# Turning the attention queries of head groups 1 to 3 through a DRAM bounce and a VectorE block transpose instead of TensorE

A Trainium2 kernel in raw Bass, reviewed for correctness before it was run.

## The reference

~~~python
import jax
import jax.numpy as jnp
from jax import lax
import numpy as np
D_MODEL = 2048
BATCH = 1
SEQ = 256
DEPTH = 1
GDN_HEAD_DIM = 128
GDN_HEADS = D_MODEL // GDN_HEAD_DIM
GDN_WIDTH = GDN_HEADS * GDN_HEAD_DIM
CONV_K = 4
CHUNK = 64
SWA_HEAD_DIM = 64
SWA_Q_HEADS = D_MODEL // SWA_HEAD_DIM
SWA_KV_HEADS = SWA_Q_HEADS // 8
SWA_Q_WIDTH = SWA_Q_HEADS * SWA_HEAD_DIM
SWA_KV_WIDTH = SWA_KV_HEADS * SWA_HEAD_DIM
WINDOW = 128
N_BRANCH = 2
D_FF = 4 * D_MODEL
PROJ_SIZES = (3 * GDN_WIDTH, GDN_WIDTH, GDN_HEADS, GDN_HEADS, SWA_Q_WIDTH, SWA_KV_WIDTH, SWA_KV_WIDTH, N_BRANCH * D_MODEL)
D_IN = 3 * GDN_WIDTH + GDN_WIDTH + 2 * GDN_HEADS + SWA_Q_WIDTH + 2 * SWA_KV_WIDTH + N_BRANCH * D_MODEL
NORM_EPS = 1e-6
kernel_name = "hybrid_gdn_swa_gated_parallel_trunk"
def rms_norm(x, gain):
    xf = x.astype(jnp.float32)
    y = xf * lax.rsqrt(jnp.mean(xf * xf, axis=-1, keepdims=True) + NORM_EPS)
    return (y * gain.astype(jnp.float32)).astype(x.dtype)
def l2_normalize(x):
    xf = x.astype(jnp.float32)
    return xf * lax.rsqrt(jnp.sum(xf * xf, axis=-1, keepdims=True) + NORM_EPS)
def causal_depthwise_conv(x, w):
    return lax.conv_general_dilated(
        x, w[:, None, :].astype(x.dtype), window_strides=(1,), padding=[(w.shape[0] - 1, 0)],
        dimension_numbers=("NWC", "WIO", "NWC"), feature_group_count=x.shape[-1])
def alibi_slopes(n_heads):
    return 2.0 ** (-8.0 * jnp.arange(1, n_heads + 1, dtype=jnp.float32) / n_heads)
def gated_delta_rule(q, k, v, g, beta):
    B, T, H, Dk = q.shape
    Dv = v.shape[-1]
    N = T // CHUNK
    f32 = jnp.float32
    def to_chunks(t):
        return t.astype(f32).reshape(B, N, CHUNK, H, -1).transpose(0, 3, 1, 2, 4)
    q = to_chunks(q) * (Dk ** -0.5)
    k = to_chunks(k)
    v = to_chunks(v)
    g = to_chunks(g[..., None])[..., 0]
    beta = to_chunks(beta[..., None])
    decay = jnp.cumsum(g, axis=-1)
    idx = jnp.arange(CHUNK)
    causal = idx[:, None] >= idx[None, :]
    strict = idx[:, None] > idx[None, :]
    gamma = jnp.exp(jnp.where(causal, decay[..., :, None] - decay[..., None, :], -jnp.inf))
    k_beta = k * beta
    a_low = jnp.where(strict, jnp.einsum("bhnid,bhnjd->bhnij", k_beta, k) * gamma, 0.0)
    rhs = jnp.concatenate([v * beta, k_beta * jnp.exp(decay)[..., None]], axis=-1)
    sol = lax.linalg.triangular_solve(a_low + jnp.eye(CHUNK, dtype=f32), rhs,
                                      left_side=True, lower=True, unit_diagonal=True)
    u, w = sol[..., :Dv], sol[..., Dv:]
    qk = jnp.einsum("bhnid,bhnjd->bhnij", q, k) * gamma
    q_dec = q * jnp.exp(decay)[..., None]
    k_dec = k * jnp.exp(decay[..., -1:] - decay)[..., None]
    chunk_decay = jnp.exp(decay[..., -1])
    def step(state, inp):
        qk_n, q_n, w_n, u_n, k_n, d_n = inp
        v_new = u_n - jnp.einsum("bhcd,bhde->bhce", w_n, state)
        o_n = jnp.einsum("bhcd,bhde->bhce", q_n, state) + jnp.einsum("bhij,bhje->bhie", qk_n, v_new)
        state = state * d_n[..., None, None] + jnp.einsum("bhcd,bhce->bhde", k_n, v_new)
        return state, o_n
    xs = tuple(jnp.moveaxis(t, 2, 0) for t in (qk, q_dec, w, u, k_dec, chunk_decay))
    _, o = lax.scan(step, jnp.zeros((B, H, Dk, Dv), f32), xs)
    return o.transpose(1, 0, 3, 2, 4).reshape(B, T, H, Dv)
def gdn_branch(qkv, z, b_logit, a_logit, conv_w, a_log, dt_bias, norm_g):
    B, T, _ = qkv.shape
    f32 = jnp.float32
    qkv_c = jax.nn.silu(causal_depthwise_conv(qkv, conv_w))
    q, k, v = jnp.split(qkv_c, 3, axis=-1)
    def heads(t):
        return t.reshape(B, T, GDN_HEADS, GDN_HEAD_DIM)
    q = l2_normalize(heads(q))
    k = l2_normalize(heads(k))
    beta = jax.nn.sigmoid(b_logit.astype(f32))
    g = -jnp.exp(a_log.astype(f32)) * jax.nn.softplus(a_logit.astype(f32) + dt_bias.astype(f32))
    o = gated_delta_rule(q, k, heads(v), g, beta)
    o = rms_norm(o, norm_g) * jax.nn.silu(heads(z).astype(f32))
    return o.reshape(B, T, GDN_WIDTH).astype(qkv.dtype)
def sliding_window_gqa(q, k, v, sinks):
    B, T, _ = q.shape
    NB = T // WINDOW
    G = SWA_Q_HEADS // SWA_KV_HEADS
    f32 = jnp.float32
    qb = q.reshape(B, NB, WINDOW, SWA_KV_HEADS, G, SWA_HEAD_DIM)
    def band(t):
        tb = t.reshape(B, NB, WINDOW, SWA_KV_HEADS, SWA_HEAD_DIM)
        prev = jnp.pad(tb, ((0, 0), (1, 0), (0, 0), (0, 0), (0, 0)))[:, :-1]
        return jnp.concatenate([prev, tb], axis=2)
    kb, vb = band(k), band(v)
    scores = jnp.einsum("bnqkgd,bnskd->bnkgqs", qb, kb).astype(f32) * (SWA_HEAD_DIM ** -0.5)
    qi = jnp.arange(WINDOW)[:, None]
    sj = jnp.arange(2 * WINDOW)[None, :]
    dist = qi + WINDOW - sj
    in_window = (dist >= 0) & (dist < WINDOW)
    after_start = (jnp.arange(NB)[:, None, None] > 0) | (sj >= WINDOW)[None]
    valid = in_window[None] & after_start
    slopes = alibi_slopes(SWA_Q_HEADS).reshape(SWA_KV_HEADS, G)
    bias = -slopes[:, :, None, None] * dist.astype(f32)
    scores = jnp.where(valid[None, :, None, None], scores + bias, -jnp.inf)
    sink = sinks.astype(f32).reshape(SWA_KV_HEADS, G)[:, :, None, None]
    m = jnp.maximum(scores.max(axis=-1, keepdims=True), sink)
    p = jnp.exp(scores - m)
    probs = (p / (p.sum(axis=-1, keepdims=True) + jnp.exp(sink - m))).astype(v.dtype)
    o = jnp.einsum("bnkgqs,bnskd->bnqkgd", probs, vb)
    return o.reshape(B, T, SWA_Q_WIDTH)
def setup_inputs(seed: int = 0) -> dict:
    key = jax.random.key(seed)
    ks = jax.random.split(key, 16)
    f32 = jnp.float32
    nrm = lambda k, shape, scale: jax.random.normal(k, shape, f32) * scale
    dt = jnp.exp(jax.random.uniform(ks[5], (DEPTH, GDN_HEADS), f32, np.log(1e-3), np.log(1e-1)))
    return {
        "x": jax.random.normal(ks[0], (BATCH, SEQ, D_MODEL), f32),
        "norm1_g": 1.0 + nrm(ks[1], (DEPTH, D_MODEL), 0.02),
        "w_in": nrm(ks[2], (DEPTH, D_MODEL, D_IN), D_MODEL ** -0.5),
        "conv_w": nrm(ks[3], (DEPTH, CONV_K, 3 * GDN_WIDTH), CONV_K ** -0.5),
        "a_log": jnp.log(jax.random.uniform(ks[4], (DEPTH, GDN_HEADS), f32, 1.0, 16.0)),
        "dt_bias": dt + jnp.log(-jnp.expm1(-dt)),
        "gdn_norm_g": 1.0 + nrm(ks[6], (DEPTH, GDN_HEAD_DIM), 0.02),
        "attn_sinks": nrm(ks[7], (DEPTH, SWA_Q_HEADS), 0.5),
        "w_branch_gdn": nrm(ks[8], (DEPTH, GDN_WIDTH, D_MODEL), GDN_WIDTH ** -0.5),
        "w_branch_swa": nrm(ks[9], (DEPTH, SWA_Q_WIDTH, D_MODEL), SWA_Q_WIDTH ** -0.5),
        "w_out": nrm(ks[10], (DEPTH, D_MODEL, D_MODEL), D_MODEL ** -0.5),
        "norm2_g": 1.0 + nrm(ks[11], (DEPTH, D_MODEL), 0.02),
        "w_ff_up": nrm(ks[12], (DEPTH, D_MODEL, D_FF), D_MODEL ** -0.5),
        "w_ff_down": nrm(ks[13], (DEPTH, D_FF, D_MODEL), D_FF ** -0.5),
        "final_norm_g": 1.0 + nrm(ks[14], (D_MODEL,), 0.02),
    }
def reference(x, norm1_g, w_in, conv_w, a_log, dt_bias, gdn_norm_g, attn_sinks, w_branch_gdn,
              w_branch_swa, w_out, norm2_g, w_ff_up, w_ff_down, final_norm_g):
    split_points = [int(s) for s in np.cumsum(PROJ_SIZES)[:-1]]
    for l in range(DEPTH):
        h = rms_norm(x, norm1_g[l])
        proj = h @ w_in[l]
        qkv_g, z, b_logit, a_logit, q_s, k_s, v_s, gate_logits = jnp.split(proj, split_points, axis=-1)
        y_gdn = gdn_branch(qkv_g, z, b_logit, a_logit, conv_w[l], a_log[l], dt_bias[l],
                           gdn_norm_g[l]) @ w_branch_gdn[l]
        y_swa = sliding_window_gqa(q_s, k_s, v_s, attn_sinks[l]) @ w_branch_swa[l]
        gates = jax.nn.sigmoid(gate_logits.astype(jnp.float32)).astype(x.dtype)
        g_gdn, g_swa = jnp.split(gates, N_BRANCH, axis=-1)
        x = x + (g_gdn * y_gdn + g_swa * y_swa) @ w_out[l]
        h = rms_norm(x, norm2_g[l])
        x = x + jnp.square(jax.nn.relu(h @ w_ff_up[l])) @ w_ff_down[l]
    return rms_norm(x, final_norm_g)
_drawn_inputs = setup_inputs
def setup_inputs(seed=0):
    import zlib
    import numpy as np
    out = dict(_drawn_inputs(seed))
    spreads = {}
    factors = {'norm1_g': 4.347,
     'gdn_norm_g': 8.0,
     'attn_sinks': 142.203,
     'norm2_g': 12.745,
     'final_norm_g': 21.416}
    for name, (base, spread) in spreads.items():
        noise = np.random.default_rng([zlib.crc32(name.encode()), seed]).standard_normal(out[name].shape)
        drawn = base * np.exp(spread * noise) if base else spread * noise
        out[name] = jnp.asarray(drawn.astype(out[name].dtype))
    for name, factor in factors.items():
        out[name] = (out[name] * factor).astype(out[name].dtype)
    return out
~~~

## The kernel before

This version passed the check below.

Parts that the change does not touch are left out, as marked.

~~~python
from contextlib import ExitStack
import concourse.bass as bass
from concourse import mybir
import numpy as np
ALU = mybir.AluOpType
ACT = mybir.ActivationFunctionType
F32 = mybir.dt.float32
F32R = mybir.dt.float32r
U32 = mybir.dt.uint32
AX_X = mybir.AxisListType.X
P = 128
T = 256
NT = T // P
D = 2048
KT = D // P
DFF = 4 * D
NB = 512
HG = 4
NG = 4
C = 64
NCH = T // C
U = NT * HG
HQ = 8
CK = 2
CPO = KT // CK
RING = 4
AHEAD = 3
EPS = 1e-6
NEG = -3.0e38
LEVELS = 5
OUT_SWA = 4 * NG
OUT_MIX1 = OUT_SWA + 5
OUT_MIX2 = OUT_MIX1 + 8
OUT_WO = OUT_MIX2 + 8
OUT_FF = OUT_WO + 4
FF_UP, FF_DOWN = 8, 4
CH_FF = OUT_FF * CPO
CH_HALF = FF_UP * CPO + FF_DOWN * 2 * CPO
N_CHUNKS = CH_FF + 2 * CH_HALF
G, BETA, BHALF, K_OUT, K_DEC, DCOL, Q_OUT, CHDEC0, CHDEC1 = range(9)
M_AT, M_X, M_U, M_V, M_B0, M_B1, M_KQ = range(7)
ITEM_K, ITEM_Q, ITEM_V, ITEM_Z = range(4)
PE_ROWS, PE_KK, PE_KQ, PE_QT = -4, 19, 30, 58
PE_INV_V = (30, 35, 41, 46, 51)
PE_INV_U = (32, 37, 43, 48, 53)
PE_P1, PE_P2, PE_P3 = (None, 74, 85, 92), (69, 79, 89, 93), (70, 80, 90, None)
ACT_CONV = {ITEM_K: -35, ITEM_Q: -19, ITEM_V: -3}
ACT_TANH = {ITEM_K: -27, ITEM_Q: -9, ITEM_V: 5}
ACT_NSQ = {ITEM_K: -2, ITEM_Q: 11}
ACT_EXP, ACT_NORM, ACT_VB, ACT_Z, ACT_QT = -1, 1, 22, 33, 27
ACT_SOLVE = 24
ACT_VO = (32, 38, 43, 46)
ACT_OSQ = (41, 48)
DVE_CW, DVE_PAR = -38, -17
DVE_FRONT = {ITEM_K: -37, ITEM_Q: -25, ITEM_V: -9}
DVE_TAPS = {ITEM_K: (-36, -35, -34), ITEM_Q: (-19, -14, -12), ITEM_V: (-4, -3, -1)}
DVE_SILU = {ITEM_K: -17, ITEM_Q: -5, ITEM_V: 5}
DVE_BACK = {ITEM_K: -16, ITEM_Q: -3, ITEM_V: 8}
DVE_ROWS, DVE_NK, DVE_KK, DVE_EYE, DVE_KQM, DVE_NQ, DVE_Z = -4, 0, 6, 8, 10, 36, 33
DVE_W = (11, 13, 16, 18, 21)
DVE_INV = (12, 15, 17, 20, 22)
DVE_RH, DVE_O, DVE_S = (None, 35, 41, 45), (None, 36, 42, 46), (31, 36, 42, None)
DVE_OSUM, DVE_OSCALE, DVE_OT = 50, 51, 52
OG_AT = (86, 86, 86, 66)
SP_OUT, SP_BACK = (16, 23, 31), (18, 26, 33)
SP_K, SP_Q, SP_V, SP_O, SP_DIST = (0, 3), (5, 7), (14, 16), (36, 38), 4
STEPS, HALVES = 64, 128
PAIRS, QUADS = HQ // 2, HQ // 4
SWA_MIXED, SWA_TURN = (2, 18), (13, 29)
Q = 32
UP_T, UP_HI, UP_LO = range(0, 8), 10, 13
PAIR_T, PAIR_HI, PAIR_LO = range(0, 8), (10, 12), (12, 14)
BIAS, EXPS, PNORM = (2, 5, 18, 21), (4, 7, 20, 23), (8, 11, 24, 27)
OS_HI, OS_LO = (8, 24), (9, 25)
CUT, LAST_QUAD = (26, 10), 4 * (HQ // 4) - 1
SP_PROB = (14, 17)
def hybrid_trunk(nc, x, weights, w_ba, colp_d, rowp_d, masks_d, dist_d, fgain_d, out):
    with ExitStack() as ctx:
        def sb(name, shape, dt=F32, where=ctx):
            return where.enter_context(nc.sbuf_tensor(name, shape, dt))
        def sem(name):
            return ctx.enter_context(nc.semaphore(name))
        masks = sb("masks_sb", [P, 4 * P + 16 * C])
        colp = sb("colp_sb", [P, 48 * 4 + 2 * KT + 3])
        rowp = sb("rowp_sb", [P, 128])
# ... lines 86 to 92 left out
        hT_lo = sb("hT_lo", [P, KT, T], F32R)
        xres = sb("xres", [P, NT, D])
        kT = sb("kT", [P, 4, T])
        vs = sb("vs", [P, NT, 4 * C])
        with ExitStack() as first:
            wba = sb("wba", [P, 2 * NB], F32R, first)
        with ExitStack() as mixers:
            og_hi = sb("og_hi", [P, KT, T], F32R, mixers)
            og_lo = sb("og_lo", [P, KT, T], F32R, mixers)
            with ExitStack() as gdn:
# ... lines 103 to 111 left out
                S = sb("S", [P, HG, P], where=gdn)
# ... lines 113 to 116 left out
            with ExitStack() as swa:
                os_hi = sb("os_hi", [P, KT, T], F32R, swa)
                os_lo = sb("os_lo", [P, KT, T], F32R, swa)
                gb = sb("gb", [P, NT, NB], where=swa)
                qTs = sb("qTs", [P, 4, T], where=swa)
                dist = sb("dist_sb", [P, 4 * P], where=swa)
                sbuf_s = sb("sbuf_s", [P, 4, 3 * P], where=swa)
# ... lines 124 to 134 left out
            rbuf = sb("rbuf", [P, 2, NT, NB], where=mlp)
            nat = sb("nat", [P, NT, D], where=mlp)
            fgain = sb("fgain_sb", [P, D], where=mlp)
        acc = ctx.enter_context(nc.psum_tensor("acc", [P, 2, NT, NB], F32))
        J = ctx.enter_context(nc.psum_tensor("J", [P, 4, NB], F32))
        ident, tri, chunk_ones, ones = (masks[:, i * P:(i + 1) * P] for i in range(4))
        (tri64, eye64, upi, up, nlow1, nup1, *levels) = (
            masks[:, 4 * P + i * C:4 * P + (i + 1) * C] for i in range(16))
        up_level, low_level = levels[:LEVELS], levels[LEVELS:]
        fronts = [a[:, 12:16].rearrange("p a t -> p (a t)").bitcast(F32) for a in (og_hi, og_lo)]
        bounce = [nc.dram_tensor(f"bounce{i}", (P, NT * NB), F32, kind="Internal").ap() for i in range(2)]
        q_acc, q_tanh = (xres[:, t, KT * C:].rearrange("p (h t) -> p h t", h=HG) for t in range(NT))
        k_bounce, q_bounce, v_bounce, o_bounce = (
            nc.dram_tensor(f"{i}_bounce", (P, U * P), F32, kind="Internal").ap() for i in "kqvo")
        p_bounce = nc.dram_tensor("p_bounce", (P, 8 * P), F32, kind="Internal").ap()
        keyed_q = keyed[:].rearrange("k (r w t i) -> k w t r i", r=P // Q, w=4, t=NT)
        last_cut = prob32[:].rearrange("k (w n) -> k w n", w=4)
        k_rows, q_rows = (xres[:, t, 0:U * P] for t in range(NT))
        k_tanh, v_rows = k_rows.rearrange("p (h t) -> p h t", h=HG), fronts[1]
        o_turning = vb[:].rearrange("p t n -> p (t n)")
# ... lines 155 to 159 left out
        slopes, sinks = rowp[:, 64:96], rowp[:, 96:128]
        def row_scale(k, t):
            return stat[:, 16 + 2 * k + t:17 + 2 * k + t]
        Q_SCALE, GATE_SCALE = 3, 4
        RH = mats[:, M_B0].rearrange("p u c -> p (u c)")
        VO = mats[:, M_V].rearrange("p u c -> p (u c)")
# ... lines 166 to 204 left out
        def o_rows(g):
            return xres[:, 1, U * P:] if g < NG - 1 else rawg[:, ITEM_V].rearrange("p t n -> p (t n)")
        def mat(i):
            return mats[:, i]
        def s_new(hd):
            m, par = divmod(hd, 2)
            return J[:, 1, (2 + m) * P:(3 + m) * P] if par else J[:, 2, m * P:(m + 1) * P]
        def og_head(og, g, hd):
            return og[:, g * HG + hd].rearrange("p (c a j) -> p c a j", c=NCH, j=Q)
        def o_turned(g, m, par):
            return o_rows(g).rearrange("p (b a c m j) -> p b m c a j", b=2, a=2, c=NCH, m=2)[:, 1 - par, m]
        uq = zs2[:, 0:U * C].rearrange("p (u c) -> p u c", u=U)
        osq = [mat(i).rearrange("p (h a) c -> p h (a c)", h=HG) for i in (M_KQ, M_AT)]
        def by_parity(a):
            return a.rearrange("p (a b) c -> p b a c", b=2)
        level_out = J[:, 0:2, 0:U * C // 2].rearrange("p b (a c) -> p b a c", c=C)
        def scu(kind):
            return scg[:, kind * U:(kind + 1) * U]
        def wide(a, n):
            return a.unsqueeze(2).broadcast_to([a.shape[0], a.shape[1], n])
        def turned_up(p):
            return nat[:, p, NB:NB + 4 * T]
        def spare(t):
# ... lines 228 to 232 left out
        Y_DVE = (slice(0, NB // 2), slice(NB // 2, NB), slice(NB, 2 * NB), slice(3 * NB + NB // 2, 4 * NB))
        Y_ACT = (slice(2 * NB, 2 * NB + NB // 2), slice(2 * NB + NB // 2, 3 * NB + NB // 2))
        LAST = (slice(3 * NB, 3 * NB + NB // 2), slice(3 * NB + NB // 2, 4 * NB))
        X_COLS = (slice(0, NB // 2), slice(NB // 2, NB), *(slice(i * NB, (i + 1) * NB) for i in range(1, 4)))
# ... lines 237 to 261 left out
        qt_done, qt_copied = sem("qt_done"), sem("qt_copied")
        s_ready, p1_done, rh_done, p2_done, vo_done, vq_done, o_done, p3_done = (
            sem(n) for n in ("s_ready", "p1_done", "rh_done", "p2_done", "vo_done", "vq_done", "o_done", "p3_done"))
        osq_done, ossq_done, or_done, on_done, og_hi_done, og_lo_done = (
            sem(n) for n in ("osq_done", "ossq_done", "or_done", "on_done", "og_hi_done", "og_lo_done"))
        kv_a, kv_d, kv_T, kT_done, sq_a, sq_d = (sem(n) for n in ("kv_a", "kv_d", "kv_T", "kT_done", "sq_a", "sq_d"))
        dist_in, q_T, qT_a, qT_d = (sem(n) for n in ("dist_in", "q_T", "qT_a", "qT_d"))
        score_done, bias_done, pick_link, max_link, negm_done, exps_done = (
            sem(n) for n in ("score_done", "bias_done", "pick_link", "max_link", "negm_done", "exps_done"))
        p_T32, p_out, p_in = sem("p_T32"), sem("p_out"), sem("p_in")
        p_T, pT_copied, own_cut, prev_cut, pv_done, l_link, prob_done = (sem(n) for n in ("p_T", "pT_copied", "own_cut", "prev_cut", "pv_done", "l_link", "prob_done"))
        os_hi_done, os_lo_done = sem("os_hi_done"), sem("os_lo_done")
        gate_done, merged, merge_link = sem("gate_done"), sem("merged"), sem("merge_link")
        relu_done, relu_sq, up_T, act_hi_done, act_lo_done = (
            sem(n) for n in ("relu_done", "relu_sq", "up_T", "act_hi_done", "act_lo_done"))
        x_added, y_dve, y_act, y_out = sem("x_added"), sem("y_dve"), sem("y_act"), sem("y_out")
        half_used, half_added, nat_ready, nat_link = (sem(n) for n in ("half_used", "half_added", "nat_ready", "nat_link"))
        block = ctx.enter_context(nc.Block())
        @block.sync
        def _(sp):
            def x_part(n):
                cols = X_COLS[n]
                sp.dma_start(xres[:, :, cols], x[:, :, cols]).then_inc(x_in[n], 16)
            for c in range(2):
                x_part(c)
# ... lines 287 to 292 left out
            def front_write(k):
                w, n = divmod(k, 3)
                sp.wait_ge(rawg_done, 4 * w + n + 1)
                if k > 1:
                    sp.wait_ge(front_T, k - 1)
                sp.dma_start(bounce[k % 2], slot(n)).then_inc(front_out, 16)
            def front_read(k):
                sp.wait_ge(front_out, 16 * (k + 1))
# ... lines 301 to 305 left out
                for p in range(P // Q):
                    for t in range(NT):
                        sp.dma_start(fronts[k % 3 % 2][p * Q:(p + 1) * Q].rearrange("j (t q f) -> j t q f", t=NT, q=P // Q)[:, t],
                                     kept[:, p, t]).then_inc(front_in, 16)
            def quarters(dst, kept, done):
                for to in range(P // Q):
                    sp.dma_start(dst[to * Q:(to + 1) * Q].rearrange("i (r f) -> i r f", r=P // Q),
                                 kept.rearrange("(r i) (p f) -> i p r f", i=Q, p=P // Q)[:, to]).then_inc(done, 16)
            def turn_back(c, g):
                if c == SP_K[0]:
# ... lines 316 to 355 left out
                with sp.Fori(a, b) as q:
                    for i in range(RING):
                        sp.wait_ge(lo_ready, RING * q + (i - RING + 1))
                        sp.dma_start(raw[:, i], weights[bass.ds(RING * q + i, 1)].rearrange(
                            "a p n -> p (a n)")).then_inc(raw_in[i], 16)
            first_swa = OUT_MIX1 * CPO // RING
            groups(RING, RING * first_swa + SP_DIST)
            sp.wait_ge(og_lo_done, 2 * NG + 2)
            sp.dma_start(dist[:], dist_d).then_inc(dist_in, 16)
            def turn_probs(c):
                for n in range(LAST_QUAD):
                    if c == CPO * n + SP_PROB[0]:
                        sp.wait_ge(p_T32, n + 1)
                        sp.dma_start(p_bounce, prob32[:]).then_inc(p_out, 16)
                    if c == CPO * n + SP_PROB[1]:
                        sp.wait_ge(p_out, 16 * (n + 1))
                        if n:
                            sp.wait_ge(pv_done, n)
                        quarters(keyed, p_bounce, p_in)
            first_mixed, last_mixed = OUT_MIX1 * CPO, OUT_MIX2 * CPO + 2 * RING
            for c in range(RING * first_swa + SP_DIST, last_mixed):
                turn_probs(c - first_mixed)
                sp.wait_ge(lo_ready, c - RING + 1)
                sp.dma_start(raw[:, c % RING], weights[c]).then_inc(raw_in[c % RING], 16)
            stream(last_mixed // RING, OUT_FF * CPO // RING)
            sp.dma_start(fgain[:], fgain_d).then_inc(dist_in, 16)
            stream(OUT_FF * CPO // RING, N_CHUNKS // RING)
            for t in range(NT):
                for n, w in enumerate(Y_DVE):
                    sp.wait_ge(y_dve, len(Y_DVE) * t + n + 1)
                    sp.dma_start(out[:, t, w], nat[:, t, w]).then_inc(y_out, 16)
            sp.wait_ge(y_out, 16 * (len(Y_DVE) + len(Y_ACT)) * NT)
        @block.tensor
        def _(pe):
            mm, tr = nc.tensor.matmul, nc.tensor.transpose
            def product(par, t, aT_hi, aT_lo, c, k, first, last):
                kt = c * CK + k
                w, tok, o = slice(k * NB, (k + 1) * NB), slice(t * P, (t + 1) * P), acc[:, par, t]
                mm(o, aT_hi[:, kt, tok], w_hi[:, c % RING, w], start=first, stop=False)
                mm(o, aT_hi[:, kt, tok], w_lo[:, c % RING, w], start=False, stop=False)
# ... lines 396 to 490 left out
            def gdn_step(s, g):
# ... lines 492 to 519 left out
                for c in range(NCH):
# ... lines 521 to 544 left out
                    if s == PE_P3[c]:
# ... lines 546 to 552 left out
                        ins.then_inc(p3_done, 1)
            def turn_q(j):
                pe.wait_ge(sq_a, j + 1)
                pe.wait_ge(sq_d, j + 1)
                for m in range(HG):
                    for t in range(NT):
                        ins = tr(J[:, m, (2 + t) * P:(3 + t) * P],
                                 xres[:, t, j * NB + m * P:j * NB + (m + 1) * P], ident)
                ins.then_inc(q_T, 1)
            def values(n):
                j = n // QUADS
                if n < LAST_QUAD:
                    pe.wait_ge(p_in, 16 * (P // Q) * (n + 1))
                    pe.wait_ge(prev_cut, n + 1)
                pe.wait_ge(os_lo_done, min(n, LAST_QUAD - 1))
                at = 3 * P if n < LAST_QUAD else 2 * P
                for a in range(2):
# ... lines 570 to 582 left out
            def scores(n):
                j, q = divmod(n, QUADS)
                for a in range(2):
                    for pb in range(2):
                        r = slice(pb * C, pb * C + C)
                        mm(J[:, 2 * a + pb, 0:P], qTs[r, 2 * q + a, 0:P], kT[r, j, 0:P], start=True, stop=True)
                        ins = mm(J[:, 2 * a + pb, P:3 * P], qTs[r, 2 * q + a, P:T], kT[r, j], start=True, stop=True)
                ins.then_inc(score_done, 1)
            def turn_probs():
                for a in range(2):
                    for t in range(NT):
                        for pb in range(2):
                            ins = tr(J[:, 2 * t + a, pb * P:(pb + 1) * P], prob[:, 2 * a + pb, t * P:(t + 1) * P], ident)
                ins.then_inc(p_T, 1)
            def swa_step(h, j):
                if j == 0 and h == 0:
                    turn_q(0)
                for q in range(QUADS):
                    n = QUADS * j + q
                    if h == SWA_MIXED[q]:
                        pe.wait_ge(qT_a, j + 1)
                        pe.wait_ge(qT_d, j + 1)
                        if n > 1:
                            values(n - 2)
                        if n:
                            pe.wait_ge(bias_done, 2 * n)
                        scores(n)
                    if h == SWA_TURN[q]:
                        if n == LAST_QUAD:
                            pe.wait_ge(prob_done, 2 * n + 2)
                            pe.wait_ge(os_lo_done, n - 1)
                            turn_probs()
                        elif q == QUADS - 1:
                            pe.wait_ge(bias_done, 2 * n + 2)
                            pe.wait_ge(os_lo_done, n - 1)
                            turn_q(j + 1)
            def decay_step(h):
                if h == 19:
                    pe.wait_ge(params_in, 64)
                    pe.wait_ge(wba_ready, 2)
                    for kt in range(KT):
                        w = slice(kt * 64, (kt + 1) * 64)
                        o = J[0:64, 1, 0:T]
                        mm(o, wba[:, w], hT_hi[:, kt, :], start=(kt == 0), stop=False)
                        ins = mm(o, wba[:, w], hT_lo[:, kt, :], start=False, stop=(kt == KT - 1))
# ... lines 628 to 685 left out
            pe.wait_ge(kT_done, 1)
            pe.wait_ge(sq_a, 3)
            pe.wait_ge(sq_d, 3)
            def mix1(j):
                c0 = j * (2 * CPO) + OUT_MIX1 * CPO
# ... lines 691 to 732 left out
        def _(act):
            A = nc.scalar.activation
            def split(q, k):
# ... lines 736 to 739 left out
                if not isinstance(q, int) or RING * q + k > RING - 1:
                    act.wait_ge(chunk_used, RING * q + (k - RING + 1))
                A(w_hi[:, slot], raw[:, slot], ACT.Copy).then_inc(hi_ready, 1)
            def output(q0, jobs, epilogue, nch=CPO, h0=0, turned=None):
                for c in range(nch):
# ... lines 745 to 798 left out
            def gdn_step(h, g):
# ... lines 800 to 861 left out
                for c in range(NCH):
                    if h == ACT_VO[c]:
                        act.wait_ge(p2_done, NCH * g + (c + 1))
                        A(VO[:, 0:2 * P], J[:, 1, 0:2 * P], ACT.Copy).then_inc(vo_done, 1)
                        if c == 0:
                            A(vU[:, 0:2 * P], J[:, 3, 0:2 * P], ACT.Copy).then_inc(o_done, 1)
                        else:
                            A(VO[:, 2 * P:4 * P], J[:, 3, 0:2 * P], ACT.Copy).then_inc(vq_done, 1)
                for t in range(NT):
                    if h == ACT_OSQ[t]:
# ... lines 872 to 876 left out
            def og_step(h, g):
                if g >= 0 and h == OG_AT[g]:
                    act.wait_ge(o_in, 16 * (P // Q) * (g + 1))
                    for b in range(2):
                        for par in range(2):
                            ins = A(og_head(og_hi, g, 2 * b + par), o_turned(g, b, par), ACT.Copy, scale=gdn_gain)
                        ins.then_inc(og_hi_done, 1)
            def take_q(j):
                act.wait_ge(q_T, j + 1)
                A(qTs[:, 0:2].rearrange("p a (t q) -> p a t q", t=NT), spare(0).rearrange("p a (t q) -> p a t q", t=NT),
                  ACT.Copy).then_inc(qT_a, 1)
            def take_values(n):
                act.wait_ge(pv_done, n + 1)
                act.wait_ge(bias_done, min(2 * n + 6, 4 * PAIRS))
                if n == LAST_QUAD - 1:
                    act.wait_ge(pv_done, n + 2)
# ... lines 893 to 896 left out
            def swa_step(h, j):
                if j == 0 and h == 0:
                    take_q(0)
                for i in range(PAIRS):
                    n, a = divmod(PAIRS * j + i, 2)
# ... lines 902 to 912 left out
                for q in range(QUADS):
                    n = QUADS * j + q
                    if h == OS_HI[q] and n > 1:
                        take_values(n - 2)
                    if h == SWA_TURN[q]:
                        if n == LAST_QUAD:
                            act.wait_ge(p_T, 1)
                            A(prob[:, :, 0:P].rearrange("p (a b) q -> p a b q", a=2),
                              J[:, 0:2, 0:2 * P].rearrange("p a (b q) -> p a b q", b=2), ACT.Copy).then_inc(pT_copied, 1)
                        elif q == QUADS - 1:
                            take_q(j + 1)
            act.dma_start(masks[:, 0:P], masks_d[:, 0:P]).then_inc(ident_in, 16)
            act.dma_start(colp[:, 192:], colp_d[:, 192:]).then_inc(colp_in, 16)
            act.wait_ge(half_ready, 1)
            A(part[:, 0, 0:1], stat[:, 4:5], ACT.Copy)
            def first_split(c, k, landed, done):
                w = slice(k * NB, (k + 1) * NB)
                act.wait_ge(landed, 16)
                A(w_hi[:, c, w], raw[:, c, w], ACT.Copy).then_inc(done, 1)
            first_split(0, 0, first_in[0], first_hi)
            act.wait_ge(colp_in, 16)
# ... lines 934 to 942 left out
            def decay_step(h):
                if h < 2 * 2 * 4 and h % 2 == 0:
# ... lines 945 to 948 left out
                    act.wait_ge(x_in[i + 1], 16)
                    A(nat1[:, t, w], xres[:, t, w], ACT.Square, accum_out=part[:, t, i:i + 1]).then_inc(ssq_x, 1)
                if h == 17:
                    act.wait_ge(params_in, 64)
                    A(wba_hi, w_ba_sb, ACT.Copy).then_inc(wba_ready, 1)
                if h == 22:
                    act.wait_ge(ba_link, 1)
# ... lines 956 to 1011 left out
            def kv_step(h):
# ... lines 1013 to 1015 left out
                if h == 66:
                    act.wait_ge(kv_T, 1)
                    for b in range(2):
                        ins = A(kT[:, 2 * b:2 * b + 2], J[:, b].rearrange("p (a t) -> p a t", a=2), ACT.Copy)
                    ins.then_inc(kT_done, 1)
            for n in range(5):
                def ops(n=n):
                    if n == 0:
                        act.wait_ge(k_out, 16 * NG)
                        A(kdup[:, 0].rearrange("p (k d c) -> p k d c", k=4, d=2),
                          acc[:, 0, 0, 0:T].rearrange("p (k c) -> p k c", k=4).unsqueeze(2).broadcast_to([P, 4, 2, C]), ACT.Copy,
                          scale=row_scale(0, 0))
                        A(vs[:, 0], acc[:, 0, 0, T:2 * T], ACT.Copy, scale=row_scale(0, 0)).then_inc(kv_a, 1)
                    else:
                        A(xres[:, 0, (n - 1) * NB:n * NB], acc[:, n % 2, 0], ACT.Copy,
                          scale=row_scale(Q_SCALE, 0)).then_inc(sq_a, 1)
                q = (OUT_SWA + n) * (CPO // RING)
                output(q, kv_step, read(q + CPO // RING, ops), h0=16 * n)
            def gate(par, k):
                def ops():
                    if not isinstance(k, int) or k > 0:
                        act.wait_ge(merged, k)
                    for t in range(NT):
                        ins = A(gb[:, t], acc[:, par, t], ACT.Tanh, scale=row_scale(GATE_SCALE, t))
                    ins.then_inc(gate_done, 1)
                return ops
# ... lines 1042 to 1074 left out
            def up_job(p, kt, cnt):
                def job(h):
                    if h == UP_HI:
                        act.wait_ge(up_T, cnt)
                        A(act_hi[:, bass.ds(kt, 4), :], turned_up(p).rearrange("p (a t) -> p a t", a=4), ACT.Copy).then_inc(act_hi_done, 1)
                return job
            for hf in range(2):
# ... lines 1082 to 1097 left out
            for t in range(NT):
# ... lines 1099 to 1104 left out
                for i, w in enumerate(Y_ACT):
                    if i:
                        act.wait_ge(nat_link, 2 * t + 1)
                    A(nat[:, t, w], nat[:, t, w], ACT.Copy, scale=row_scale(2, t)).then_inc(y_act, 1)
                    act.wait_ge(y_act, 2 * t + i + 1)
                    act.dma_start(out[:, t, w], nat[:, t, w]).then_inc(y_out, 16)
        @block.vector
        def _(dve):
            V = nc.vector
# ... lines 1114 to 1175 left out
            def gdn_step(h, g):
# ... lines 1177 to 1214 left out
                if h == DVE_ROWS:
# ... lines 1216 to 1218 left out
                    ts(mat(M_X), mat(M_V), 0.0, None, ALU.min)
                    ts(mat(M_U), mat(M_V), 0.0, None, ALU.max).then_inc(arg_done, 1)
                if h == DVE_NK:
                    dve.wait_ge(nsq_done, 2 * g + 1)
                    ts(rg[:, 0], rg[:, 0], 1.0, 4 * EPS, ALU.mult, ALU.add).then_inc(nssq_done, 1)
                    dve.wait_ge(nssq_done, g + 1)
                    V.reciprocal(rg[:, 4], rg[:, 0]).then_inc(inv_link, 1)
# ... lines 1226 to 1306 left out
            def og_step(h, g):
                if g >= 0 and h == OG_AT[g]:
                    for b in range(2):
# ... lines 1310 to 1315 left out
                        ins.then_inc(og_lo_done, 1)
            def take_q(j):
                dve.wait_ge(q_T, j + 1)
                V.tensor_copy(qTs[:, 2:4].rearrange("p a (t q) -> p a t q", t=NT),
                              spare(1).rearrange("p a (t q) -> p a t q", t=NT)).then_inc(qT_d, 1)
            def take_values(n):
                dve.wait_ge(os_hi_done, n + 1 if n < LAST_QUAD - 1 else LAST_QUAD + 1)
                for a in range(2):
                    hi, lo = (o[:, 2 * n + a].rearrange("p (t q) -> p t q", t=NT) for o in (os_hi, os_lo))
                    at = 3 * P if n < LAST_QUAD else 2 * P
                    ins = tt(lo, J[:, 2 * a:2 * a + 2, at:at + P], hi.bitcast(F32), ALU.subtract)
                ins.then_inc(os_lo_done, 1)
            def cut_step(n):
                if 0 <= n < LAST_QUAD:
# ... lines 1330 to 1338 left out
            def swa_step(h, j):
                if j == 0 and h == 0:
                    take_q(0)
                for i in range(PAIRS):
                    pair, a = slice(2 * i, 2 * i + 2), i % 2
                    two = slice(2 * a, 2 * a + 2)
                    if h == BIAS[i]:
                        dve.wait_ge(score_done, QUADS * j + i // 2 + 1)
                        if i == 0:
                            dve.wait_ge(dist_in, 16)
                        if PAIRS * j + i > 1:
                            dve.wait_ge(exps_done, PAIRS * j + i - 1)
                        for pb in range(2):
                            ins = stt(out=sbuf_s[:, 2 * a + pb], in0=dist[:, 0:3 * P],
                                      scalar=slopes[:, j * HQ + 2 * i + pb:j * HQ + 2 * i + pb + 1],
                                      in1=J[:, 2 * a + pb, 0:3 * P], op0=ALU.mult, op1=ALU.add)
                        ins.then_inc(bias_done, 1)
                        dve.wait_ge(bias_done, PAIRS * j + (i + 1))
                        tt(sbuf_s[:, two, P:2 * P], sbuf_s[:, two, P:2 * P], sbuf_s[:, two, 2 * P:3 * P], ALU.max).then_inc(pick_link, 1)
                        dve.wait_ge(pick_link, PAIRS * j + (i + 1))
# ... lines 1359 to 1364 left out
                for i in range(PAIRS):
                    pair, a = slice(2 * i, 2 * i + 2), i % 2
                    if h == PNORM[i]:
# ... lines 1368 to 1372 left out
                        for pb in range(2):
                            for t, keys in ((0, slice(0, P)), (1, slice(P, 2 * P))):
                                ins = ts(prob[:, 2 * a + pb, keys], prob[:, 2 * a + pb, keys], lsum[:, 2 * i + pb, t:t + 1], None,
                                         ALU.mult)
                        ins.then_inc(prob_done, 1)
                for q in range(QUADS):
                    n = QUADS * j + q
                    if h == OS_LO[q] and n > 1:
                        take_values(n - 2)
                    if h == SWA_TURN[q]:
# ... lines 1383 to 1389 left out
                            dve.wait_ge(own_cut, n + 1)
                            tt(cut[:, :, :, 0:P], turned, cut[:, :, :, P:2 * P], ALU.subtract).then_inc(prev_cut, 1)
                        else:
                            dve.wait_ge(prob_done, 2 * n + 2)
                            if n:
                                dve.wait_ge(p_out, 16 * n)
                            V.transpose(prob32[:].rearrange("p (r u i) -> p r u i", r=P // Q, u=8),
                                        prob[:].rearrange("p w n -> p (w n)").rearrange("p (u r j) -> p r u j", r=P // Q, u=8)).then_inc(p_T32, 1)
                            if q == QUADS - 1:
                                take_q(j + 1)
                    if h == CUT[q]:
                        cut_step(n if q == 0 else n - 2)
            def row_sums(k):
                dve.wait_ge(ssq_x, 4 * k + 8)
                V.tensor_reduce(stat[:, 0:2], part[:, :, 0:4], AX_X, ALU.add).then_inc(sum_link, 1)
                dve.wait_ge(sum_link, k + 1)
                ts(stat[:, 0:2], stat[:, 0:2], 1.0 / D, EPS, ALU.mult, ALU.add).then_inc(sum_ready, 1)
            def turn_last(k, then=None):
                def job(h):
# ... lines 1409 to 1453 left out
            def decay_step(h):
# ... lines 1455 to 1462 left out
                if h == 22:
# ... lines 1464 to 1470 left out
                    dve.wait_ge(ba_link, 2)
                    ts(mx, a2, 0.0, None, ALU.max).then_inc(ba_link, 1)
                    dve.wait_ge(ba_act, 4)
                    dve.wait_ge(ba_link, 3)
# ... lines 1475 to 1477 left out
                    ts(flat(BETA), tb, 0.5, 0.5, ALU.mult, ALU.add)
                    ts(flat(BHALF), tb, 0.25, 0.25, ALU.mult, ALU.add).then_inc(ba_link, 1)
                    dve.wait_ge(g_ready, 1)
                    for ck in range(2):
                        ts(flat(CHDEC0 + ck), flat(G), chunk_sel[:, ck:ck + 1], None, ALU.mult).then_inc(g_ready, 1)
                if h == 32:
                    dve.wait_ge(ba_act, 5)
# ... lines 1485 to 1527 left out
            for n in range(5):
                def ops(n=n):
                    if n == 0:
                        dve.wait_ge(k_out, 16 * NG)
                        ts(kdup[:, 1].rearrange("p (k d c) -> p k d c", k=4, d=2),
                           acc[:, 0, 1, 0:T].rearrange("p (k c) -> p k c", k=4).unsqueeze(2).broadcast_to([P, 4, 2, C]),
                           row_scale(0, 1), None, ALU.mult)
                        ts(vs[:, 1], acc[:, 0, 1, T:2 * T], row_scale(0, 1), None, ALU.mult).then_inc(kv_d, 1)
                    else:
                        ts(xres[:, 1, (n - 1) * NB:n * NB], acc[:, n % 2, 1], row_scale(Q_SCALE, 1), None,
                           ALU.mult).then_inc(sq_d, 1)
                q = (OUT_SWA + n) * (CPO // RING)
                output(q, last_step, read(q + CPO // RING, ops), h0=16 * n)
            for j in range(4):
                q = j * 4 + OUT_MIX1 * 2
                def merge(j=j):
                    dve.wait_ge(gate_done, j + 1)
                    dve.wait_ge(q_T, j + 1)
                    for t in range(NT):
                        ins = stt(out=xres[:, t, bass.ds(j * NB, NB)], in0=gb[:, t], scalar=1.0, in1=acc[:, 0, t],
                                  op0=ALU.add, op1=ALU.mult)
                    ins.then_inc(merged, 1)
                output(q, lambda h, j=j: swa_step(h, j), lambda: None, h0=0)
                output(q + 2, lambda h, j=j: swa_step(h, j), read(q + 4, merge), h0=16)
            def last_values(h):
                if h == OS_LO[0]:
                    take_values(LAST_QUAD - 1)
                    take_values(LAST_QUAD)
            for j in range(4):
                q = j * 4 + OUT_MIX2 * 2
                def merge(j=j):
                    dve.wait_ge(gate_done, j + 5)
                    for t in range(NT):
                        ins = stt(out=gb[:, t], in0=gb[:, t], scalar=1.0, in1=acc[:, 0, t], op0=ALU.add, op1=ALU.mult)
                    ins.then_inc(merge_link, 1)
                    dve.wait_ge(merge_link, j + 1)
                    dst = xres[:, :, j * NB:(j + 1) * NB]
                    tt(dst, dst, gb[:], ALU.add).then_inc(merged, 1)
                output(q, turn_pair(1, j - 1, merged, 4 + j) if j else last_values, lambda: None)
# ... lines 1567 to 1623 left out
            dve.wait_ge(sum_link, 3)
            ts(stat[:, 2:4], stat[:, 0:2], 1.0 / D, EPS, ALU.mult, ALU.add).then_inc(sum_link, 1)
            for t in range(NT):
                dve.wait_ge(half_used, t + 1)
# ... lines 1628 to 1631 left out
                for w in LAST:
                    tt(nat[:, t, w], xres[:, t, w], fgain[:, w], ALU.mult).then_inc(nat_link, 1)
                dve.wait_ge(ssq_x, 17 + 2 * t)
                dve.wait_ge(sum_link, 4)
# ... lines 1636 to 1640 left out
                for w in Y_DVE:
                    ts(nat[:, t, w], nat[:, t, w], row_scale(2, t), None, ALU.mult).then_inc(y_dve, 1)
        @block.gpsimd
        def _(pool):
# ... lines 1645 to 1651 left out
            pool.dma_start(rowp[:], rowp_d).then_inc(params_in, 16)
            pool.dma_start(masks[:, P:], masks_d[:, P:]).then_inc(params_in, 16)
            pool.dma_start(colp[:, 0:192], colp_d[:, 0:192]).then_inc(params_in, 16)
            pool.wait_ge(half_ready, 1)
            row_factor(0)
            pool.wait_ge(r_x, 1)
            for k, f in ((Q_SCALE, 0.125), (GATE_SCALE, 0.5)):
                ts(stat[:, 16 + 2 * k:18 + 2 * k], stat[:, 16:18], f, None, ALU.mult).then_inc(r_x, 1)
            def group(g):
                def power(i, wait, value, done):
# ... lines 1662 to 1686 left out
            for b in range(4):
                pool.wait_ge(turn_T, CPO + 2 * b + 2)
                cols = slice(b * NB, (b + 1) * NB)
                pool.dma_start(xres[:, :, cols], x[:, :, cols]).then_inc(x_back[b], 16)
            row_factor(1)
            pool.wait_ge(dist_in, 32)
            for i in range(3):
                pool.wait_ge(x_added, 9 + i)
                w = slice(i * NB, (i + 1) * NB)
                tt(nat[:, :, w], xres[:, :, w], over(fgain[:, w], NT), ALU.mult).then_inc(nat_ready, 1)
            for t in range(NT):
                pool.wait_ge(sum_ready, 3 + t)
# ... lines 1699 to 1722 left out
def kernel(**inputs):
# ... lines 1724 to 1729 left out
    W = 4 * D
# ... lines 1731 to 1757 left out
    rows = [_np.tile(a["dt_bias"][0], 2), _np.tile(a["a_log"][0], 2), slopes, a["attn_sinks"][0]]
    arrays = {
# ... lines 1760 to 1764 left out
        "rowp": _np.tile(_np.concatenate(rows)[None, :], (P, 1)),
        "masks": mask_constants(),
        "dist": distances(),
        "fgain": _np.tile(a["final_norm_g"][None, :], (P, 1)),
# ... lines 1769 to 1771 left out
    ap = {k: nc.dram_tensor(k, v.shape, _mybir.dt.from_np(v.dtype), kind="ExternalInput").ap() for k, v in arrays.items()}
    y = nc.dram_tensor("y", (T, D), F32, kind="ExternalOutput").ap()
# ... lines 1774 to 1777 left out
~~~

## The change

The sliding-window queries of groups 1 to 3 no longer take TensorE transposes and PSUM evacuations. ACT and DVE write them into `xres` with 32-column blocks regrouped, the sync queue sends them to `bounce` and reads them back into the retired GDN mask columns (`query`), and one DVE 32x32 block transpose puts them into `qTs`. Group 0 keeps the TensorE path because it is needed at once. Three new semaphores, `q_sent`, `q_landed` and `q_turned`, order the trip, and `SP_QUERY` sets the chunks at which the sync queue issues its two halves.

~~~diff
--- before.py
+++ after.py
@@ -72,9 +72,9 @@
 PAIR_T, PAIR_HI, PAIR_LO = range(0, 8), (10, 12), (12, 14)
 BIAS, EXPS, PNORM = (2, 5, 18, 21), (4, 7, 20, 23), (8, 11, 24, 27)
 OS_HI, OS_LO = (8, 24), (9, 25)
 CUT, LAST_QUAD = (26, 10), 4 * (HQ // 4) - 1
-SP_PROB = (14, 17)
+SP_PROB, SP_QUERY = (14, 17), (3, 11)
 def hybrid_trunk(nc, x, weights, w_ba, colp_d, rowp_d, masks_d, dist_d, fgain_d, out):
     with ExitStack() as ctx:
         def sb(name, shape, dt=F32, where=ctx):
             return where.enter_context(nc.sbuf_tensor(name, shape, dt))
@@ -140,8 +140,9 @@
         ident, tri, chunk_ones, ones = (masks[:, i * P:(i + 1) * P] for i in range(4))
         (tri64, eye64, upi, up, nlow1, nup1, *levels) = (
             masks[:, 4 * P + i * C:4 * P + (i + 1) * C] for i in range(16))
         up_level, low_level = levels[:LEVELS], levels[LEVELS:]
+        query = masks[:, 4 * P:4 * P + 16 * C]
         fronts = [a[:, 12:16].rearrange("p a t -> p (a t)").bitcast(F32) for a in (og_hi, og_lo)]
         bounce = [nc.dram_tensor(f"bounce{i}", (P, NT * NB), F32, kind="Internal").ap() for i in range(2)]
         q_acc, q_tanh = (xres[:, t, KT * C:].rearrange("p (h t) -> p h t", h=HG) for t in range(NT))
         k_bounce, q_bounce, v_bounce, o_bounce = (
@@ -214,8 +215,14 @@
         def o_turned(g, m, par):
             return o_rows(g).rearrange("p (b a c m j) -> p b m c a j", b=2, a=2, c=NCH, m=2)[:, 1 - par, m]
         uq = zs2[:, 0:U * C].rearrange("p (u c) -> p u c", u=U)
         osq = [mat(i).rearrange("p (h a) c -> p h (a c)", h=HG) for i in (M_KQ, M_AT)]
+        def query_cols(t, j):
+            cols = xres[:, t, j * NB:(j + 1) * NB]
+            return cols.rearrange("q (p m i) -> q m p i", p=P // Q, m=4) if j else cols.rearrange(
+                "q (m p i) -> q m p i", p=P // Q, m=4)
+        def query_src(t, n):
+            return acc[:, n % 2, t].rearrange("q (m p i) -> q m p i", p=P // Q, m=4)
         def by_parity(a):
             return a.rearrange("p (a b) c -> p b a c", b=2)
         level_out = J[:, 0:2, 0:U * C // 2].rearrange("p b (a c) -> p b a c", c=C)
         def scu(kind):
@@ -267,8 +274,9 @@
         kv_a, kv_d, kv_T, kT_done, sq_a, sq_d = (sem(n) for n in ("kv_a", "kv_d", "kv_T", "kT_done", "sq_a", "sq_d"))
         dist_in, q_T, qT_a, qT_d = (sem(n) for n in ("dist_in", "q_T", "qT_a", "qT_d"))
         score_done, bias_done, pick_link, max_link, negm_done, exps_done = (
             sem(n) for n in ("score_done", "bias_done", "pick_link", "max_link", "negm_done", "exps_done"))
+        q_sent, q_landed, q_turned = sem("q_sent"), sem("q_landed"), sem("q_turned")
         p_T32, p_out, p_in = sem("p_T32"), sem("p_out"), sem("p_in")
         p_T, pT_copied, own_cut, prev_cut, pv_done, l_link, prob_done = (sem(n) for n in ("p_T", "pT_copied", "own_cut", "prev_cut", "pv_done", "l_link", "prob_done"))
         os_hi_done, os_lo_done = sem("os_hi_done"), sem("os_lo_done")
         gate_done, merged, merge_link = sem("gate_done"), sem("merged"), sem("merge_link")
@@ -361,8 +369,24 @@
             first_swa = OUT_MIX1 * CPO // RING
             groups(RING, RING * first_swa + SP_DIST)
             sp.wait_ge(og_lo_done, 2 * NG + 2)
             sp.dma_start(dist[:], dist_d).then_inc(dist_in, 16)
+            def turn_queries(c):
+                for j in range(1, 4):
+                    if c == 2 * CPO * (j - 1) + SP_QUERY[0]:
+                        if j == 1:
+                            sp.wait_ge(sq_a, 4)
+                            sp.wait_ge(sq_d, 4)
+                        sp.dma_start(bounce[j % 2].rearrange("q (t n) -> q t n", t=NT), xres[:, :, j * NB:(j + 1) * NB]).then_inc(q_sent, 16)
+                    if c == 2 * CPO * (j - 1) + SP_QUERY[1]:
+                        sp.wait_ge(q_sent, 16 * j)
+                        if j > 1:
+                            sp.wait_ge(q_turned, j - 1)
+                        kept = bounce[j % 2].rearrange("(q j) (t p f) -> j p t q f", j=Q, t=NT, p=P // Q)
+                        for p in range(P // Q):
+                            for t in range(NT):
+                                sp.dma_start(query[p * Q:(p + 1) * Q].rearrange("j (t q f) -> j t q f", t=NT, q=P // Q)[:, t],
+                                             kept[:, p, t]).then_inc(q_landed, 16)
             def turn_probs(c):
                 for n in range(LAST_QUAD):
                     if c == CPO * n + SP_PROB[0]:
                         sp.wait_ge(p_T32, n + 1)
@@ -373,8 +397,9 @@
                             sp.wait_ge(pv_done, n)
                         quarters(keyed, p_bounce, p_in)
             first_mixed, last_mixed = OUT_MIX1 * CPO, OUT_MIX2 * CPO + 2 * RING
             for c in range(RING * first_swa + SP_DIST, last_mixed):
+                turn_queries(c - first_mixed)
                 turn_probs(c - first_mixed)
                 sp.wait_ge(lo_ready, c - RING + 1)
                 sp.dma_start(raw[:, c % RING], weights[c]).then_inc(raw_in[c % RING], 16)
             stream(last_mixed // RING, OUT_FF * CPO // RING)
@@ -599,10 +624,12 @@
                     turn_q(0)
                 for q in range(QUADS):
                     n = QUADS * j + q
                     if h == SWA_MIXED[q]:
-                        pe.wait_ge(qT_a, j + 1)
-                        pe.wait_ge(qT_d, j + 1)
+                        pe.wait_ge(qT_a, 1)
+                        pe.wait_ge(qT_d, 1)
+                        if j:
+                            pe.wait_ge(q_turned, j)
                         if n > 1:
                             values(n - 2)
                         if n:
                             pe.wait_ge(bias_done, 2 * n)
@@ -611,12 +638,8 @@
                         if n == LAST_QUAD:
                             pe.wait_ge(prob_done, 2 * n + 2)
                             pe.wait_ge(os_lo_done, n - 1)
                             turn_probs()
-                        elif q == QUADS - 1:
-                            pe.wait_ge(bias_done, 2 * n + 2)
-                            pe.wait_ge(os_lo_done, n - 1)
-                            turn_q(j + 1)
             def decay_step(h):
                 if h == 19:
                     pe.wait_ge(params_in, 64)
                     pe.wait_ge(wba_ready, 2)
@@ -918,10 +941,8 @@
                         if n == LAST_QUAD:
                             act.wait_ge(p_T, 1)
                             A(prob[:, :, 0:P].rearrange("p (a b) q -> p a b q", a=2),
                               J[:, 0:2, 0:2 * P].rearrange("p a (b q) -> p a b q", b=2), ACT.Copy).then_inc(pT_copied, 1)
-                        elif q == QUADS - 1:
-                            take_q(j + 1)
             act.dma_start(masks[:, 0:P], masks_d[:, 0:P]).then_inc(ident_in, 16)
             act.dma_start(colp[:, 192:], colp_d[:, 192:]).then_inc(colp_in, 16)
             act.wait_ge(half_ready, 1)
             A(part[:, 0, 0:1], stat[:, 4:5], ACT.Copy)
@@ -1026,9 +1047,9 @@
                           acc[:, 0, 0, 0:T].rearrange("p (k c) -> p k c", k=4).unsqueeze(2).broadcast_to([P, 4, 2, C]), ACT.Copy,
                           scale=row_scale(0, 0))
                         A(vs[:, 0], acc[:, 0, 0, T:2 * T], ACT.Copy, scale=row_scale(0, 0)).then_inc(kv_a, 1)
                     else:
-                        A(xres[:, 0, (n - 1) * NB:n * NB], acc[:, n % 2, 0], ACT.Copy,
+                        A(query_cols(0, n - 1), query_src(0, n), ACT.Copy,
                           scale=row_scale(Q_SCALE, 0)).then_inc(sq_a, 1)
                 q = (OUT_SWA + n) * (CPO // RING)
                 output(q, kv_step, read(q + CPO // RING, ops), h0=16 * n)
             def gate(par, k):
@@ -1395,9 +1416,12 @@
                                 dve.wait_ge(p_out, 16 * n)
                             V.transpose(prob32[:].rearrange("p (r u i) -> p r u i", r=P // Q, u=8),
                                         prob[:].rearrange("p w n -> p (w n)").rearrange("p (u r j) -> p r u j", r=P // Q, u=8)).then_inc(p_T32, 1)
                             if q == QUADS - 1:
-                                take_q(j + 1)
+                                dve.wait_ge(q_landed, 16 * NT * (P // Q) * (j + 1))
+                                dve.wait_ge(score_done, n + 1)
+                                V.transpose(qTs[:].rearrange("d m (b j) -> d b m j", j=Q),
+                                            query.rearrange("p (b m i) -> p b m i", m=4, i=Q)).then_inc(q_turned, 1)
                     if h == CUT[q]:
                         cut_step(n if q == 0 else n - 2)
             def row_sums(k):
                 dve.wait_ge(ssq_x, 4 * k + 8)
@@ -1533,17 +1557,20 @@
                            acc[:, 0, 1, 0:T].rearrange("p (k c) -> p k c", k=4).unsqueeze(2).broadcast_to([P, 4, 2, C]),
                            row_scale(0, 1), None, ALU.mult)
                         ts(vs[:, 1], acc[:, 0, 1, T:2 * T], row_scale(0, 1), None, ALU.mult).then_inc(kv_d, 1)
                     else:
-                        ts(xres[:, 1, (n - 1) * NB:n * NB], acc[:, n % 2, 1], row_scale(Q_SCALE, 1), None,
+                        ts(query_cols(1, n - 1), query_src(1, n), row_scale(Q_SCALE, 1), None,
                            ALU.mult).then_inc(sq_d, 1)
                 q = (OUT_SWA + n) * (CPO // RING)
                 output(q, last_step, read(q + CPO // RING, ops), h0=16 * n)
             for j in range(4):
                 q = j * 4 + OUT_MIX1 * 2
                 def merge(j=j):
                     dve.wait_ge(gate_done, j + 1)
-                    dve.wait_ge(q_T, j + 1)
+                    if j:
+                        dve.wait_ge(q_sent, 16 * j)
+                    else:
+                        dve.wait_ge(q_T, 1)
                     for t in range(NT):
                         ins = stt(out=xres[:, t, bass.ds(j * NB, NB)], in0=gb[:, t], scalar=1.0, in1=acc[:, 0, t],
                                   op0=ALU.add, op1=ALU.mult)
                     ins.then_inc(merged, 1)
~~~

## The check

The check is the build for the chip, then a run in the instruction-level simulator with its race detector on. The run must end, and the outputs must be finite and agree with the reference within bounds. The ways it can end:

A. it passes
B. a data race: two accesses to the same memory (SBUF, PSUM or DRAM) that nothing orders, a PSUM bank conflict among them
C. a semaphore race: a wait that different increments can meet, or an increment or clear that is not ordered with a wait and can change what the wait sees
D. deadlock or hang: instructions wait on each other for ever, whether the build finds the cycle, the simulator stops, or the run times out
E. NaN or inf turns up in an output or on the way
F. wrong values: finite, but they differ from the reference by more than the check allows
G. a read of memory that was never written or still holds another tile's data, or an access out of bounds
H. the build refuses the kernel: no space, an operand or instruction that the hardware rules do not allow, or a check of the builder such as low-precision accumulation
I. the chip stops the program with an error

## The review, before the run

**Sync-queue schedule: the place that deserves the least trust.** `turn_queries` is called only from `for c in range(RING * first_swa + SP_DIST, last_mixed)`, with argument `c - first_mixed`.

- `CPO = 16 // 2 = 8` and `OUT_MIX1 = 16 + 5 = 21`, so `first_mixed = 168`.
- `first_swa = 168 // 4 = 42`, so `RING * first_swa` is also 168.
- `SP_DIST` is 4, so the loop starts at c = 172 and the first argument is 4.

The send of group j fires at `c == 2 * CPO * (j - 1) + SP_QUERY[0]`, which is 3, 19 and 35. The read-back fires at 11, 27 and 43. Relative chunk 3 is chunk 171, which `groups(RING, RING * first_swa + SP_DIST)` streams before the loop begins. Python therefore never emits the j = 1 send, nor its waits on `sq_a` and `sq_d`.

At relative chunk 11 the j = 1 read-back is emitted, starting with `sp.wait_ge(q_sent, 16 * j)`, that is 16. `q_sent` is incremented only by the sends. The first emitted send is j = 2 at relative chunk 19, later in the same sync program. The queue thus waits on its own later instruction while `q_sent` is 0.

Weight chunk 179 and everything after it is never loaded. ACT, DVE and PE run out of chunks inside the second MIX1 output, before step 29 of group 0. No other engine raises `q_sent`; DVE only waits on it in `merge`. The Trainium skill's Debugging Trainium Hangs page lists an unsatisfiable semaphore wait as a kernel-level hang cause.

**Layout.** Safe on paper. For j ≥ 1 the `xres` column is p·128 + m·32 + i for channel m·128 + p·32 + i. The read-back puts token t·128 + q·32 + j on partition p·32 + j at column t·512 + q·128 + m·32 + i. With b = 4t + q, the block transpose writes `qTs[p*32+i, m, b*32+j]`, which matches the old `turn_q` and `take_q` result. Group 0 goes through an identity rearrange.

**Counts.** One read-back is 4·2 DMAs of 16, or 128, matching `16 * NT * (P // Q) * (j + 1)`. `q_turned` rises by one for each of groups 0 to 2, and PE waits for j. `qT_a` and `qT_d` now reach 1, which is all PE asks.

**Reuse in flight.**
- `query` lies over mask columns 512 to 1535, the GDN constants. `ident` is outside it. The sync queue has already passed `sp.wait_ge(og_lo_done, 2 * NG + 2)`.
- `query` is refilled only after `q_turned >= j - 1`.
- `bounce[1]` is used again at j = 3. The j = 2 read-back first waits for `q_turned >= 1`, which implies the j = 1 reads have landed.
- `qTs` is overwritten after `dve.wait_ge(score_done, n + 1)`, so the last scores have read it.
- `merge` overwrites group j's `xres` columns after `q_sent >= 16 * j`. Group 0 keeps its `q_T` wait.

**PSUM.** Without `turn_q(j + 1)`, its `bias_done` wait is gone. `values(n - 2)` still waits for `prev_cut`. In DVE order that cut, at step 26 of the previous group, follows the bias reads at 18 and 21. `scores` keeps `bias_done >= 2 * n`. No bank conflict found.

**Build and operands.** The new access patterns have three free dims, like the existing `kdup` and `prob32` ones. All operands are fp32, and the transpose blocks are 32x32. No new allocation in SBUF or PSUM.

**Numerics and unwritten reads.** Only data movement changes. `query` holds mask data before the first landing, and DVE waits for `q_landed`, so nothing stale would be read.

Chances: A 3%, B 2%, C 1%, D 91%, E 0.5%, F 1%, G 0.5%, H 1%, I 0%.

Forecast: D.

## The result

The version deadlocked.

~~~text
DeadlockException: Deadlock detected!
simulate(): machine quiescent with 42 timeline(s) still parked — deadlock:
  core 0 I-10760: parked on SemWait { wait: SyncWait { sync_type: semaphore, id: 120, ant_name: Some("raw_in3"), wait_mode: sem_ge_imm, wait_value: Some(720), wait_reg: None }, receive_overhead_ns: 4 }
  core 0 I-13581: parked on SemWait { wait: SyncWait { sync_type: semaphore, id: 121, ant_name: Some("hi_ready"), wait_mode: sem_ge_imm, wait_value: Some(180), wait_reg: None }, receive_overhead_ns: 7 }
  core 0 I-13583: parked on DeviceAcquire { device: Engine { engine: DVE, component: WAIT_STAGE }, role: OTHER, parts: DeviceParts { mask: 65535, mode: 0 } }
  core 0 I-13585: parked on DeviceAcquire { device: Engine { engine: DVE, component: WAIT_STAGE }, role: OTHER, parts: DeviceParts { mask: 65535, mode: 0 } }
  core 0 I-15309: parked on SemWait { wait: SyncWait { sync_type: semaphore, id: 129, ant_name: Some("turn_T"), wait_mode: sem_ge_imm, wait_value: Some(10), wait_reg: None }, receive_overhead_ns: 8 }
  core 0 I-4788: parked on DeviceAcquire { device: Engine { engine: PE, component: WAIT_STAGE }, role: OTHER, parts: DeviceParts { mask: 65535, mode: 0 } }
  core 0 I-4788: parked on SemWait { wait: SyncWait { sync_type: semaphore, id: 122, ant_name: Some("lo_ready"), wait_mode: sem_ge_imm, wait_value: Some(180), wait_reg: None }, receive_overhead_ns: 29 }
  core 0 I-4789: parked on DeviceAcquire { device: Engine { engine: PE, component: WAIT_STAGE }, role: OTHER, parts: DeviceParts { mask: 65535, mode: 0 } }
  core 0 I-4790: parked on DeviceAcquire { device: Engine { engine: PE, component: WAIT_STAGE }, role: OTHER, parts: DeviceParts { mask: 65535, mode: 0 } }
  core 0 I-4791: parked on DeviceAcquire { device: Engine { engine: PE, component: WAIT_STAGE }, role: OTHER, parts: DeviceParts { mask: 65535, mode: 0 } }
  core 0 I-4792: parked on DeviceAcquire { device: Engine { engine: PE, component: WAIT_STAGE }, role: OTHER, parts: DeviceParts { mask: 65535, mode: 0 } }
  core 0 I-4793: parked on DeviceAcquire { device: Engine { engine: PE, component: WAIT_STAGE }, role: OTHER, parts: DeviceParts { mask: 65535, mode: 0 } }
  core 0 I-4794: parked on DeviceAcquire { device: Engine { engine: PE, component: WAIT_STAGE }, role: OTHER, parts: DeviceParts { mask: 65535, mode: 0 } }
  core 0 I-4795: parked on DeviceAcquire { device: Engine { engine: PE, component: WAIT_STAGE }, role: OTHER, parts: DeviceParts { mask: 65535, mode: 0 } }
  core 0 I-4799: parked on DeviceAcquire { devi
~~~

## The repair

A later version passed the same check. Against the failing version:

~~~diff
--- before.py
+++ after.py
@@ -67,19 +67,19 @@
 STEPS, HALVES = 64, 128
 PAIRS, QUADS = HQ // 2, HQ // 4
 SWA_MIXED, SWA_TURN = (2, 18), (13, 29)
 Q = 32
 UP_T, UP_HI, UP_LO = range(0, 8), 10, 13
 PAIR_T, PAIR_HI, PAIR_LO = range(0, 8), (10, 12), (12, 14)
 BIAS, EXPS, PNORM = (2, 5, 18, 21), (4, 7, 20, 23), (8, 11, 24, 27)
 OS_HI, OS_LO = (8, 24), (9, 25)
 CUT, LAST_QUAD = (26, 10), 4 * (HQ // 4) - 1
-SP_PROB, SP_QUERY = (14, 17), (3, 11)
+SP_PROB, SP_QUERY = (14, 17), (10, 13)
 def hybrid_trunk(nc, x, weights, w_ba, colp_d, rowp_d, masks_d, dist_d, fgain_d, out):
     with ExitStack() as ctx:
         def sb(name, shape, dt=F32, where=ctx):
             return where.enter_context(nc.sbuf_tensor(name, shape, dt))
         def sem(name):
             return ctx.enter_context(nc.semaphore(name))
         masks = sb("masks_sb", [P, 4 * P + 16 * C])
         colp = sb("colp_sb", [P, 48 * 4 + 2 * KT + 3])
         rowp = sb("rowp_sb", [P, 128])
~~~

## Why

The fault is in the sync queue's schedule. `SP_QUERY = (3, 11)` asks for work at a chunk where the unrolled loop has not yet started.

**The missing send.** `CPO` is 8 and `OUT_MIX1` is 21, so `first_mixed = 168`. `first_swa` is 168 // 4 = 42, so `RING * first_swa` is also 168. With `SP_DIST` at 4, `for c in range(RING * first_swa + SP_DIST, last_mixed)` starts at chunk 172, and the first `turn_queries(c - first_mixed)` gets 4.

The send tests `c == 2 * CPO * (j - 1) + SP_QUERY[0]`, which is 3, 19 and 35 for j = 1, 2, 3. The value 3 is never passed. Chunk 171 falls under the earlier call `groups(RING, RING * first_swa + SP_DIST)`, which runs before `turn_queries` is even defined, so it cannot issue the send. Python drops the j = 1 send without complaint.

**The wait.** The read-back fires at 11, 27 and 43. In sync-queue code order, the j = 1 read-back at relative 11 comes first and begins with `sp.wait_ge(q_sent, 16 * j)`, that is 16. The only instruction that increments `q_sent` is the send. The first one emitted is j = 2 at relative 19, later in the same queue. The waiter therefore stands in front of its only source, and no other engine can release it.

**The message.** Relative 11 is chunk 168 + 11 = 179, and `turn_queries` is called before that chunk's load.

- Chunk 179 uses slot 179 % 4 = 3 and is the 45th chunk of that slot. 45 · 16 = 720, the value on which `raw_in3` is parked.
- `sp.wait_ge(lo_ready, c - RING + 1)` shows that chunk c takes `lo_ready` to c + 1, so 180 stands for chunk 179. `hi_ready` is parked at 180 as well.
- The DVE and PE entries on `WAIT_STAGE` fit instructions held at or behind these waits; I-4788 is listed both there and on the `lo_ready` wait.
- `turn_T` at 10 is `CPO + 2 * b + 2` with b = 0 in the gpsimd queue, which belongs to a later phase.

The printed message is cut off, and the sync queue's wait on `q_sent` is not in the part shown. It follows from the code and from the three waits that all name chunk 179.

**The repair.** It changes one line, to `SP_QUERY = (10, 13)`. Sends now fall at 10, 26 and 42 and read-backs at 13, 29 and 45. All lie inside the loop's relative range of 4 to 71, since `last_mixed` is 29 · 8 + 8 = 240. Each send precedes its read-back, and `q_sent` reaches 16, 32 and 48 as waited for. This is a cure, because the missing transfer is now issued. The same run passed, so the layout, the `q_landed` counts and the removed PE and ACT waits did not need changing.

Moving the first number from 3 to 10, inside the loop's range, is what removes this deadlock. Nothing in the deadlock requires the second number to move from 11 to 13. Why 10 was taken rather than 4, and whether 4 or (10, 11) would pass, is not settled; neither was run. The j = 1 send also waits for `sq_a` and `sq_d` to reach 4, and the code that places those epilogues is partly left out, so the earliest workable chunk cannot be read off.

## On a chip

It would hang a chip too: the sync queue would wait for `q_sent` to reach 16 while the only instructions that raise it stand behind that wait, and no further weights would load. This rests on the kernel's code and on the Trainium skill's Debugging Trainium Hangs page, which lists an unsatisfiable semaphore wait as a cause of hangs. A chip run was not made.

## The review in hindsight

The review named the fault and the letter. The deciding step was to turn the constants into numbers: "`SP_DIST` is 4, so the loop starts at c = 172 and the first argument is 4", set against sends at "3, 19 and 35". It then placed the j = 1 read-back before the j = 2 send in the same sync program and checked that no other engine raises `q_sent`. Its prediction that "Weight chunk 179 and everything after it is never loaded" agrees with the parked values 720 on `raw_in3` and 180 on `hi_ready` and `lo_ready`. The places it called safe, such as layout, counts and reuse of `bounce` and `query`, are borne out by the repair, which left them alone and passed. No real flaw is found.

## What to carry to other kernels

When work is hung on an equality test against the index of an unrolled Python loop, list the index values that the loop actually takes and check that every trigger is among them. A trigger outside the range is dropped silently at build time, and its semaphore increment goes with it. Do this above all where the start of the range is shifted by another constant, as `SP_DIST` does here. Then put each wait and its increments in the order of their queue, since a queue that waits for an increment which only its own later instruction makes never moves.
